# A change to a kernel

A Trainium2 kernel in Tile. Each change is traced through the code before it is run; then its result is given, and at the end why.

## The inputs

From the reference program:

~~~python
D_MODEL = 1024
BATCH = 1
SEQ = 1024
DEPTH = 1
GRID_W = 64
CTX_LEN = 256
N_MIXERS = 2
CONV_WIDTH = 3
GLA_HEADS = 4
GLA_DK_TOT = D_MODEL // 2
GLA_DV_TOT = D_MODEL
GLA_DK = GLA_DK_TOT // GLA_HEADS
GLA_DV = GLA_DV_TOT // GLA_HEADS
GLA_GATE_RANK = 16
GLA_TAU = 16.0
GLA_CHUNK = 64
D_FF = -(-8 * D_MODEL // (3 * 256)) * 256
N_ADA = 6
EPS = 1e-6
kernel_name = "hybrid_conv_gla_diffusion_trunk"
_drawn_inputs = setup_inputs
def setup_inputs(seed: int = 0) -> dict:
    key = jax.random.key(seed)
    ks = jax.random.split(key, 24)
    n_conv = (DEPTH + N_MIXERS - 1) // N_MIXERS
    n_gla = DEPTH // N_MIXERS
    nrm = lambda k, shape, s: jax.random.normal(k, shape, jnp.float32) * s
    d = D_MODEL
    return {
        "x": nrm(ks[0], (BATCH, SEQ, d), 1.0),
        "c": nrm(ks[1], (BATCH, d), 1.0),
        "ctx": nrm(ks[2], (BATCH, CTX_LEN, d), 1.0),
        "c_ctx": nrm(ks[3], (d,), 1.0),
        "ada_w": nrm(ks[4], (DEPTH, d, N_ADA * d), 0.5 * d ** -0.5),
        "ada_b": nrm(ks[5], (DEPTH, N_ADA * d), 0.01),
        "norm1_g": 1.0 + nrm(ks[6], (DEPTH, d), 0.02),
        "norm2_g": 1.0 + nrm(ks[7], (DEPTH, d), 0.02),
        "conv_w_in": nrm(ks[8], (n_conv, d, 3 * d), d ** -0.5),
        "conv_w": nrm(ks[9], (n_conv, CONV_WIDTH, d), CONV_WIDTH ** -0.5),
        "conv_w_out": nrm(ks[10], (n_conv, d, d), d ** -0.5),
        "gla_w_in": nrm(ks[11], (n_gla, d, 2 * GLA_DK_TOT + 2 * GLA_DV_TOT), d ** -0.5),
        "gla_b_r": nrm(ks[12], (n_gla, GLA_DV_TOT), 0.01),
        "gla_w_a1": nrm(ks[13], (n_gla, 2, d, GLA_GATE_RANK), d ** -0.5),
        "gla_w_a2": nrm(ks[14], (n_gla, 2, GLA_GATE_RANK, GLA_DK_TOT), GLA_GATE_RANK ** -0.5),
        "gla_b_a": nrm(ks[15], (n_gla, 2, GLA_DK_TOT), 0.01),
        "gla_norm_g": 1.0 + nrm(ks[16], (n_gla, GLA_DV), 0.02),
        "gla_w_out": nrm(ks[17], (n_gla, GLA_DV_TOT, d), GLA_DV_TOT ** -0.5),
        "ffn_w_in": nrm(ks[18], (DEPTH, d, 2 * D_FF), d ** -0.5),
        "ffn_w_out": nrm(ks[19], (DEPTH, D_FF, d), D_FF ** -0.5),
        "final_g": 1.0 + nrm(ks[20], (d,), 0.02),
    }
def setup_inputs(seed=0):
    import zlib
    import numpy as np
    out = dict(_drawn_inputs(seed))
    spreads = {}
    factors = {'ada_b': 3.418, 'norm1_g': 4.455, 'norm2_g': 34.029, 'final_g': 8.688}
    for name, (base, spread) in spreads.items():
        noise = np.random.default_rng([zlib.crc32(name.encode()), seed]).standard_normal(out[name].shape)
        drawn = base * np.exp(spread * noise) if base else spread * noise
        out[name] = __import__('jax').numpy.asarray(drawn.astype(out[name].dtype))
    for name, factor in factors.items():
        out[name] = (out[name] * factor).astype(out[name].dtype)
    return out
~~~

## The kernel

This version passes the check below.

~~~python
import itertools
from contextlib import ExitStack
import concourse.bass as bass
import concourse.tile as tile
from concourse import mybir
from concourse.masks import make_identity
from concourse._compat import with_exitstack
F32 = mybir.dt.float32
F32R = mybir.dt.float32r
AF = mybir.ActivationFunctionType
ALU = mybir.AluOpType
P = 128
H = 512
GRID_W = 64
EPS = 1e-6
TERMS = ((0, 0), (0, 1), (1, 0))
@with_exitstack
def trunk_kernel(ctx: ExitStack, tc: tile.TileContext, x, c, ada_w, ada_b, norm1_g, norm2_g,
                 conv_w_in, conv_w, conv_w_out, ffn_w_in, ffn_w_out, final_g, out):
    nc = tc.nc
    x, out = x[0], out[0]
    T, D = x.shape
    KD = D // P
    KH = KD // 2
    NT = T // P
    TH = H // P
    FF = ffn_w_out.shape[1]
    NF = FF // P
    FH = NF // 2
    ada_w = ada_w[0]
    conv_w_in, conv_w_out, conv_w = conv_w_in[0], conv_w_out[0], conv_w[0]
    ffn_w_in, ffn_w_out = ffn_w_in[0], ffn_w_out[0]
    cst = ctx.enter_context(tc.tile_pool(name="cst", bufs=1))
    sb = ctx.enter_context(tc.tile_pool(name="sb", bufs=1))
    dram = ctx.enter_context(tc.tile_pool(name="dram", bufs=1, space=bass.MemoryType.DRAM))
    psp = ctx.enter_context(tc.tile_pool(name="psp", bufs=8, space=bass.MemoryType.PSUM))
    def f(ap):
        return ap.bitcast(F32)
    def t_s(name, shape, dt=F32):
        return sb.tile(shape, dt, name=name, tag="s", bufs=32)
    def t_wop(name, shape):
        return sb.tile(shape, F32R, name=name, tag="wop", bufs=8)
    def t_wraw(name, shape):
        return sb.tile(shape, F32, name=name, tag="wraw", bufs=3)
    def t_T(name, shape):
        return sb.tile(shape, F32, name=name, tag="T", bufs=2)
    def t4(name):
        return sb.tile([P, D], F32, name=name, tag="t4", bufs=3)
    def t2(name):
        return sb.tile([P, H], F32, name=name, tag="t2", bufs=6)
    def tiny(name, n=1):
        return sb.tile([P, n], F32, name=name, tag="tiny", bufs=8)
    def bank(name):
        return psp.tile([P, H], F32, name=name, tag="ps")
    def split(hi, lo, raw):
        nc.scalar.copy(hi, raw)
        nc.vector.tensor_tensor(lo, raw, f(hi), op=ALU.subtract)
    def sub(o, a, b):
        nc.vector.tensor_tensor(o, a, b, op=ALU.subtract)
    def add(o, a, b):
        nc.vector.tensor_tensor(o, a, b, op=ALU.add)
    def mul(o, a, b):
        nc.vector.tensor_tensor(o, a, b, op=ALU.mult)
    ident = cst.tile([P, P], F32, name="ident")
    make_identity(nc, ident)
    ones = cst.tile([P, P], F32, name="ones")
    nc.gpsimd.memset(ones, 1.0)
    mhalf = cst.tile([P, 1], F32, name="mhalf")
    nc.gpsimd.memset(mhalf, -0.5)
    rows = t2("rows")[:, :P]
    nc.vector.memset(rows, 0.0)
    R_C, R_G1, R_G2, R_CW, R_AB = 0, KD, 2 * KD, 3 * KD, 6 * KD
    nc.sync.dma_start(rows[R_C:R_C + KD, :], c.rearrange("o (k p) -> (o k) p", p=P))
    nc.sync.dma_start(rows[R_AB:R_AB + 6 * KD, :], ada_b.rearrange("o (k p) -> (o k) p", p=P))
    nc.sync.dma_start(rows[R_G1:R_G1 + KD, :], norm1_g.rearrange("o (k p) -> (o k) p", p=P))
    nc.sync.dma_start(rows[R_G2:R_G2 + KD, :], norm2_g.rearrange("o (k p) -> (o k) p", p=P))
    nc.sync.dma_start(rows[R_CW:R_CW + 3 * KD, :], conv_w.rearrange("t (k p) -> (t k) p", p=P))
    cols_ps = bank("cols_ps")
    nc.tensor.transpose(cols_ps[:, :P], rows, ident)
    cols = cst.tile([P, P], F32, name="cols")
    nc.vector.tensor_copy(cols, cols_ps[:, :P])
    cs = cst.tile([P, KD], F32, name="cs")
    nc.scalar.activation(cs, cols[:, R_C:R_C + KD], AF.Silu)
    ab1 = cst.tile([P, 6 * KD], F32, name="ab1")
    nc.vector.tensor_scalar(ab1, cols[:, R_AB:R_AB + 6 * KD], 1.0, None, op0=ALU.add)
    aw = ada_w.rearrange("(k p) (j d) -> p k j d", p=P, j=6)
    ada_bufs = itertools.cycle([dict(tag="T", bufs=2), dict(tag="t4", bufs=3), dict(tag="t4", bufs=3),
                                dict(tag="T", bufs=2), dict(tag="t4", bufs=3)])
    def ada_sums(j0, nj, d0, w, name):
        acc = sb.tile([P, nj, w], F32, name=f"{name}_acc", tag="t2", bufs=6)
        kk = D // (nj * w)
        for k0 in range(0, KD, kk):
            raw = sb.tile([P, kk, nj, w], F32, name=f"{name}_w{k0}", **next(ada_bufs))
            for j in range(nj):
                nc.sync.dma_start(raw[:, :, j, :], aw[:, k0:k0 + kk, j0 + j, d0:d0 + w])
            for k in range(k0, k0 + kk):
                if k == 0:
                    nc.vector.tensor_scalar(acc, raw[:, 0], cs[:, 0:1], None, op0=ALU.mult)
                else:
                    nc.vector.scalar_tensor_tensor(acc, raw[:, k - k0], cs[:, k:k + 1], acc, op0=ALU.mult, op1=ALU.add)
        return acc
    scale1, shift1, scale2, shift2 = [cst.tile([P, KD], F32, name=n) for n in ("scale1", "shift1", "scale2", "shift2")]
    def ada_columns(acc, j0, d0, w, rg, scale, shift, name):
        for i in range(w // P):
            k = d0 // P + i
            ps = bank(f"{name}_ps{i}")
            nc.tensor.matmul(ps[:, 0:1], lhsT=acc[:, 0, i * P:(i + 1) * P], rhs=ones[:, 0:1], start=True, stop=True)
            nc.tensor.matmul(ps[:, 2:3], lhsT=acc[:, 1, i * P:(i + 1) * P], rhs=ones[:, 0:1], start=True, stop=True)
            nc.vector.tensor_scalar(scale[:, k:k + 1], ps[:, 2:3], ab1[:, (j0 + 1) * KD + k:(j0 + 1) * KD + k + 1],
                                    cols[:, rg + k:rg + k + 1], op0=ALU.add, op1=ALU.mult)
            bcol = R_AB + j0 * KD + k
            nc.vector.tensor_scalar(shift[:, k:k + 1], ps[:, 0:1], cols[:, bcol:bcol + 1], None, op0=ALU.add)
    def ada_row(acc, j, d0, row, name):
        ps = bank(f"{name}_ps")
        nc.tensor.matmul(ps[0:1, :], lhsT=ones[:, 0:1], rhs=acc[:, 0, :], start=True, stop=True)
        b = t2(f"{name}_b")
        nc.sync.dma_start(b[0:1, :], ada_b[0:1, j * D + d0:j * D + d0 + H])
        add(b[0:1, :], ps[0:1, :], b[0:1, :])
        nc.gpsimd.dma_start(row[:, d0:d0 + H], b[0:1, :])
    def rstd_of(sums, name):
        ms = tiny(f"{name}_ms")
        nc.vector.tensor_scalar(ms, sums, 1.0 / D, EPS, op0=ALU.mult, op1=ALU.add)
        r = tiny(f"{name}_r")
        nc.gpsimd.tensor_tensor(r, ms, mhalf, op=ALU.pow)
        return r
    def x_tiles(h):
        xn = []
        for t in range(h * TH, (h + 1) * TH):
            xt = t_s(f"x{t}", [P, D])
            last_load = nc.sync.dma_start(xt, x[t * P:(t + 1) * P, :])
            ss = tiny(f"x{t}_ss")
            xs = t4(f"xs{t}")
            nc.scalar.activation(xs, xt, AF.Square, accum_out=ss)
            r = rstd_of(ss, f"x{t}")
            nc.vector.tensor_scalar(xt, xt, r, None, op0=ALU.mult)
            xn.append(xt)
        return xn, last_load.ins
    def x_transposed(xn, k, h):
        ps = bank(f"xT{h}_{k}")
        for i in range(TH):
            nc.tensor.transpose(ps[:, i * P:(i + 1) * P], xn[i][:, k * P:(k + 1) * P], ident)
        return ps
    C0 = 2
    hT = [[t_s(f"hT{s}{k}", [P, T], F32R) for s in "hl"] for k in range(KD)]
    def modulate1(k, h, src, o):
        nc.scalar.activation(o, src, AF.Identity, scale=scale1[:, k:k + 1], bias=shift1[:, k:k + 1])
        hs = slice(h * H, (h + 1) * H)
        split(hT[k][0][:, hs], hT[k][1][:, hs], o)
    v = [[None, None] for _ in range(KH)]
    def convolve(ct, h, ps):
        hv, u, cv = [t2(f"{n}{ct}_{h}") for n in ("hv", "u", "cv")]
        nc.scalar.copy(hv, ps[0])
        mul(u, ps[1], hv)
        cw = [cols[:, R_CW + t * KD + ct:R_CW + t * KD + ct + 1] for t in range(3)]
        nc.scalar.mul(cv, u, cw[1])
        u3 = u.rearrange("p (r w) -> p r w", w=GRID_W)
        cv3 = cv.rearrange("p (r w) -> p r w", w=GRID_W)
        nc.vector.scalar_tensor_tensor(cv3[:, :, 1:], u3[:, :, :-1], cw[0], cv3[:, :, 1:], op0=ALU.mult, op1=ALU.add)
        nc.vector.scalar_tensor_tensor(cv3[:, :, :-1], u3[:, :, 1:], cw[2], cv3[:, :, :-1], op0=ALU.mult, op1=ALU.add)
        if ct % 2 == 0:
            v[ct // 2][h] = t_s(f"v{ct}_{h}", [P, 2, H])
        mul(v[ct // 2][h][:, ct % 2, :], ps[2], cv)
    def weights0(k):
        raw = t_wraw(f"w0r_{k}", [P, 3, C0 * P])
        nc.sync.dma_start(raw, conv_w_in[k * P:(k + 1) * P, :].rearrange("p (j n) -> p j n", j=3)[:, :, :C0 * P])
        w = [t_s(f"w0{s}_{k}", [P, 3, C0 * P], F32R) if k % 2 else t_wop(f"w0{s}_{k}", [P, 3, C0 * P]) for s in "hl"]
        split(*w, raw)
        return w
    def weights1(ct, j):
        c0 = j * D + ct * P
        raw = t_wraw(f"w1r_{ct}_{j}", [P, KD, P])
        last = nc.sync.dma_start(raw, conv_w_in[:, c0:c0 + P].rearrange("(k p) n -> p k n", p=P)).ins
        w = [t_wop(f"w1{s}_{ct}_{j}", [P, KD, P]) for s in "hl"]
        split(*w, raw)
        return w, last
    xn, _ = x_tiles(0)
    xT0 = [t_s(f"xT0_{k}", [P, 2, H]) for k in range(KH)]
    for k in range(KD):
        ps = x_transposed(xn, k, 0)
        nc.scalar.copy(xT0[k // 2][:, k % 2, :], ps)
    JS = (2, 1, 0)
    ps0 = {}
    w0 = []
    def term0(k, h):
        for ct in range(C0):
            for j in JS:
                if k == 0:
                    ps0[ct, j, h] = bank(f"u{ct}_{j}_{h}")
                for i, (wi, hi) in enumerate(TERMS):
                    nc.tensor.matmul(ps0[ct, j, h], lhsT=w0[k][wi][:, j, ct * P:(ct + 1) * P],
                                     rhs=hT[k][hi][:, h * H:(h + 1) * H],
                                     start=(k == 0 and i == 0), stop=(k == KD - 1 and i == 2))
    chunks = [(0, 1), (1, 1), (2, 2), (4, 2), (6, 2)]
    def columns1(k, n):
        acc = ada_sums(0, 2, k * P, n * P, f"ada_{k}")
        ada_columns(acc, 0, k * P, n * P, R_G1, scale1, shift1, f"ada_{k}")
    for k, n in chunks[:2]:
        columns1(k, n)
    for k in range(KD):
        w0.append(weights0(k))
        modulate1(k, 0, xT0[k // 2][:, k % 2, :], xT0[k // 2][:, k % 2, :])
        term0(k, 0)
        if k % 2 == 0 and k + 2 < KD:
            columns1(k + 2, 2)
    xn, last = x_tiles(1)
    for ct in range(C0):
        convolve(ct, 0, [ps0[ct, j, 0] for j in JS])
    for k in range(KD):
        ps = x_transposed(xn, k, 1)
        modulate1(k, 1, ps, t2(f"h1_{k}"))
    for k in range(KD):
        term0(k, 1)
    for ct in range(C0):
        convolve(ct, 1, [ps0[ct, j, 1] for j in JS])
    rows2 = [dram.tile([1, D], F32, name=f"g{n}_row") for n in (1, 2)]
    pending = []
    extra = [(2, 0), (2, 1), (3, 0), (3, 1), (3, 2), (3, 3), (5, 0), (5, 1)]
    per = {2: 2, 3: 1, 4: 1, 5: 2, 6: 1, 7: 1}
    def ada_finish():
        for acc, j, n in pending:
            if j == 3:
                ada_columns(acc, 3, n * 2 * P, 2 * P, R_G2, scale2, shift2, f"ada2_{n}")
            else:
                ada_row(acc, j, n * H, rows2[j == 5], f"g{j}_{n}")
        pending.clear()
    for ct in range(C0, KD):
        ws = []
        for j in JS:
            w, last = weights1(ct, j)
            ws.append(w)
        ps = [[bank(f"u{ct}_{j}_{h}") for h in range(2)] for j in JS]
        for j in range(3):
            for k in range(KD):
                for i, (wi, hi) in enumerate(TERMS):
                    for h in range(2):
                        mm = nc.tensor.matmul(ps[j][h], lhsT=ws[j][wi][:, k, :], rhs=hT[k][hi][:, h * H:(h + 1) * H],
                                              start=(k == 0 and i == 0), stop=(k == KD - 1 and i == 2))
        with tc.issue_after(mm.ins):
            ada_finish()
        for h in range(2):
            convolve(ct, h, [ps[j][h] for j in range(3)])
        for _ in range(per[ct]):
            j, n = extra.pop(0)
            with tc.issue_after(last):
                if j == 3:
                    acc = ada_sums(3, 2, n * 2 * P, 2 * P, f"ada2_{n}")
                else:
                    acc = ada_sums(j, 1, n * H, H, f"g{j}_{n}")
            pending.append((acc, j, n))
    wo = []
    for k in range(KD):
        raw = t_wraw(f"wor_{k}", [P, D])
        nc.sync.dma_start(raw, conv_w_out[k * P:(k + 1) * P, :])
        wo.append([t_s(f"wo{s}_{k}", [P, D], F32R) for s in "hl"])
        split(*wo[k], raw)
    g1 = t_T("g1", [P, D])
    nc.gpsimd.dma_start(g1, rows2[0].broadcast_to([P, D]))
    x1d = dram.tile([T, D], F32, name="x1d")
    h2 = [[None, None] for _ in range(KH)]
    A = {}
    def operand(name, kp, raw):
        A[name, kp] = [t_s(f"A{name}{s}{kp}", [P, 2, H], F32R) for s in "hl"]
        split(*A[name, kp], raw)
    def h2_of(t, xn):
        h, ts = t // TH, slice((t % TH) * P, (t % TH + 1) * P)
        for g in range(2):
            ps2 = bank(f"x1T{t}_{g}")
            for i in range(4):
                k = 4 * g + i
                nc.tensor.transpose(ps2[:, i * P:(i + 1) * P], xn[:, k * P:(k + 1) * P], ident)
            for i in range(4):
                k = 4 * g + i
                if t % TH == 0 and k % 2 == 0:
                    h2[k // 2][h] = t_s(f"h2_{k}_{h}", [P, 2, H])
                nc.vector.tensor_scalar(h2[k // 2][h][:, k % 2, ts], ps2[:, i * P:(i + 1) * P],
                                        scale2[:, k:k + 1], shift2[:, k:k + 1], op0=ALU.mult, op1=ALU.add)
    def v_tile(t):
        h, ts = t // TH, slice((t % TH) * P, (t % TH + 1) * P)
        vt = [t_wop(f"v{s}_t{t}", [P, KD, P]) for s in "hl"]
        for kp in range(KH):
            split(vt[0][:, 2 * kp:2 * kp + 2, :], vt[1][:, 2 * kp:2 * kp + 2, :], v[kp][h][:, :, ts])
        return vt
    vt = v_tile(0)
    xn = None
    for t in range(NT):
        vn = v_tile(t + 1) if t + 1 < NT else None
        xt = t4(f"xr{t}")
        nc.sync.dma_start(xt, x[t * P:(t + 1) * P, :])
        ys = [bank(f"y{t}_{n}") for n in range(2)]
        for k in range(KD):
            for n in range(2):
                for i, (vi, wi) in enumerate(TERMS):
                    mm = nc.tensor.matmul(ys[n], lhsT=vt[vi][:, k, :], rhs=wo[k][wi][:, n * H:(n + 1) * H],
                                          start=(k == 0 and i == 0), stop=(k == KD - 1 and i == 2))
        with tc.issue_after(mm.ins):
            if t == 0:
                ada_finish()
            else:
                h2_of(t - 1, xn)
        x1 = t4(f"x1_{t}")
        for n in range(2):
            ns = slice(n * H, (n + 1) * H)
            mul(x1[:, ns], ys[n], g1[:, ns])
            add(x1[:, ns], x1[:, ns], xt[:, ns])
        nc.gpsimd.dma_start(x1d[t * P:(t + 1) * P, :], x1)
        ss = tiny(f"x1_{t}_ss")
        xn = xt
        nc.scalar.activation(xn, x1, AF.Square, accum_out=ss)
        r = rstd_of(ss, f"x1_{t}")
        nc.scalar.mul(xn, x1, r)
        vt = vn
        if t == TH + 1:
            for kp in range(2):
                operand("11", kp, h2[kp][0])
    for kp in range(2):
        operand("12", kp, h2[kp + 2][0])
    def of(pair, which):
        return lambda wi, k: pair[wi][:, KH * which + k, :]
    class Pair:
        def __init__(self, ft):
            self.ft = ft
            self.raw = []
            for j in range(2):
                raw = t_wraw(f"w2r_{ft}_{j}", [P, KD, P])
                nc.sync.dma_start(raw, ffn_w_in[:, j * FF + ft * P:j * FF + (ft + 1) * P].rearrange("(k p) n -> p k n", p=P))
                self.raw.append(raw)
            self.wb = self.pair("b", self.raw[0])
            self.pa, self.pb, self.pc = [bank(f"p{n}_{ft}") for n in "abc"]
            self.w, self.started = {"P1": of(self.wb, 0), "P2": of(self.wb, 1)}, set()
        def pair(self, name, raw):
            w = [t_wop(f"B{name}{s}_{self.ft}", [P, KD, P]) for s in "hl"]
            split(*w, raw)
            return w
        def weights(self):
            b11, b21 = self.raw[0][:, :KH, :], self.raw[0][:, KH:, :]
            b12, b22 = self.raw[1][:, :KH, :], self.raw[1][:, KH:, :]
            ta, tb = [t_T(f"T{n}_{self.ft}", [P, 2, KH, P]) for n in "ab"]
            sub(ta[:, 0], b12, b11)
            sub(tb[:, 0], b22, ta[:, 0])
            sub(tb[:, 1], b21, tb[:, 0])
            wtb = self.pair("tb", tb.rearrange("p a k n -> p (a k) n"))
            sub(ta[:, 1], b22, b12)
            wta = self.pair("ta", ta.rearrange("p a k n -> p (a k) n"))
            w22 = t_wop(f"B22_{self.ft}", [P, 2, KH, P])
            split(w22[:, 0], w22[:, 1], b22)
            self.w |= {"P6": of(wtb, 0), "P4": of(wtb, 1), "P5": of(wta, 0), "P7": of(wta, 1),
                       "P3": lambda wi, k: w22[:, wi, k, :]}
        PLAN = {"P1": ("pa", "11", 0), "P2": ("pa", "12", 1), "P5": ("pc", "S1", 0), "P3": ("pc", "S4", 1),
                "P6": ("pb", "S2", 0), "P7": ("pb", "S3", 0), "P4": ("pb", "22", 1)}
        def product(self, name):
            into, aname, last = self.PLAN[name]
            ps, w = getattr(self, into), self.w[name]
            first = into not in self.started
            self.started.add(into)
            for kp in range(2):
                for kk in range(2):
                    for i, (wi, hi) in enumerate(TERMS):
                        nc.tensor.matmul(ps, lhsT=w(wi, 2 * kp + kk), rhs=A[aname, kp][hi][:, kk, :],
                                         start=(first and kp == 0 and kk == 0 and i == 0),
                                         stop=(kp == 1 and kk == 1 and i == 2),
                                         skip_group_check=not first)
            getattr(self, "after" + name)()
        def afterP1(self):
            self.e = t4(f"e_{self.ft}")
            nc.scalar.copy(self.e[:, :H], self.pa)
        def afterP2(self):
            self.sa = t2(f"sa_{self.ft}")
            nc.scalar.activation(self.sa, self.pa, AF.Silu)
        def afterP6(self):
            self.q = t2(f"q_{self.ft}")
            add(self.q, self.pb, self.e[:, :H])
        def afterP7(self):
            self.r = t2(f"r_{self.ft}")
            add(self.r, self.pb, self.e[:, :H])
            if "pc" in self.started:
                add(self.r, self.pc, self.r)
        def afterP5(self):
            if hasattr(self, "r"):
                add(self.r, self.pc, self.r)
        def afterP4(self):
            self.sc = t2(f"sc_{self.ft}")
            add(self.sc, self.pb, self.e[:, :H])
            nc.scalar.activation(self.sc, self.sc, AF.Silu)
        def afterP3(self):
            global akeep
            ft, up = self.ft, self.e[:, H:]
            add(up, self.pc, self.q)
            at = self.at = t_s(f"a_{ft}", [P, 2, H])
            mul(at[:, 1, :], self.r, self.sc)
            mul(at[:, 0, :], up, self.sa)
    ad = {n: dram.tile([FH, P, H], F32, name=f"ad_{n}") for n in ("11", "12", "22", "S1", "S2", "S3", "S4")}
    def spill(i, first, second):
        a, at = first.at, second.at
        nc.gpsimd.dma_start(ad["12"][i], at[:, 0, :])
        nc.gpsimd.dma_start(ad["22"][i], at[:, 1, :])
        sx, sy = t_s(f"asx_{i}", [P, 2, H]), t_s(f"asy_{i}", [P, 2, H])
        add(sx[:, 0, :], a[:, 1, :], at[:, 1, :])
        sub(sx[:, 1, :], sx[:, 0, :], a[:, 0, :])
        sub(sy[:, 0, :], a[:, 0, :], a[:, 1, :])
        sub(sy[:, 1, :], at[:, 0, :], sx[:, 1, :])
        nc.gpsimd.dma_start(ad["S1"][i], sx[:, 0, :])
        nc.gpsimd.dma_start(ad["S2"][i], sx[:, 1, :])
        nc.gpsimd.dma_start(ad["S3"][i], sy[:, 0, :])
        nc.gpsimd.dma_start(ad["S4"][i], sy[:, 1, :])
    two = [Pair(0), Pair(FH)]
    for name in ("P1", "P2"):
        two[0].product(name)
    h2_of(NT - 1, xn)
    for name in ("P1", "P2"):
        two[1].product(name)
    s1 = [t4(f"S1_{kp}").rearrange("p (k t) -> p k t", k=2) for kp in range(2)]
    two[0].weights()
    for kp in range(2):
        add(s1[kp], h2[kp][1], h2[kp + 2][1])
        operand("S1", kp, s1[kp])
    two[0].product("P5")
    two[1].weights()
    two[1].product("P5")
    for kp in range(2):
        sub(h2[kp][1], h2[kp][0], h2[kp][1])
        sub(h2[kp][0], s1[kp], h2[kp][0])
        operand("S2", kp, h2[kp][0])
    for p in two:
        p.product("P6")
    for kp in range(2):
        operand("S3", kp, h2[kp][1])
    for p in two:
        p.product("P7")
    for kp in range(2):
        operand("22", kp, h2[kp + 2][1])
    for p in two:
        p.product("P4")
    for kp in range(2):
        sub(h2[kp + 2][0], h2[kp + 2][0], h2[kp][0])
        operand("S4", kp, h2[kp + 2][0])
    for p in two:
        p.product("P3")
    nc.gpsimd.dma_start(ad["11"][0], two[0].at[:, 0, :])
    spill(0, *two)
    for i in range(1, FH):
        two = []
        for ft in (i, i + FH):
            p = Pair(ft)
            p.weights()
            for name in ("P1", "P6", "P2", "P7", "P5", "P4", "P3"):
                p.product(name)
            two.append(p)
            if ft == i:
                nc.gpsimd.dma_start(ad["11"][i], p.at[:, 0, :])
        spill(i, *two)
    ksteps = [(k, min(2, FH - k)) for k in range(0, FH, 2)]
    wq = {"11": (0, 0), "12": (0, 1), "21": (1, 0), "22": (1, 1)}
    def quarter(o, name, k, n):
        kh, nh = wq[name]
        r0 = (kh * FH + k) * P
        nc.sync.dma_start(o, ffn_w_out[r0:r0 + n * P, nh * H:(nh + 1) * H].rearrange("(k p) n -> p k n", p=P))
    tchain = {}
    def wsource(pname, k, n):
        def load(name, where=t_wraw):
            o = where(f"w3_{pname}_{name}_{k}", [P, 2, H])
            quarter(o[:, :n], name, k, n)
            return o[:, :n]
        if pname == "P1":
            return load("11")
        if pname == "P2":
            return load("21")
        if pname == "P3":
            return load("22")
        if pname == "P5":
            tchain[k] = load("12", t_s)
            sub(tchain[k], tchain[k], load("11"))
        elif pname == "P6":
            sub(tchain[k], load("22"), tchain[k])
        elif pname == "P4":
            sub(tchain[k], load("21"), tchain[k])
        else:
            o = load("22")
            sub(o, o, load("12"))
            return o
        return tchain[k]
    top, bot = [None] * TH, [None] * TH
    def finish(t, z):
        x1 = t4(f"x1r_{t}") if t >= TH else t_s(f"x1r_{t}", [P, D])
        nc.sync.dma_start(x1, x1d[t * P:(t + 1) * P, :])
        mul(z, z, g2)
        add(z, z, x1)
        s = tiny(f"z{t}_ss")
        nc.scalar.activation(x1, z, AF.Square, accum_out=s)
        r = rstd_of(s, f"z{t}")
        nc.vector.scalar_tensor_tensor(x1, z, r, fg, op0=ALU.mult, op1=ALU.mult)
        nc.sync.dma_start(out[t * P:(t + 1) * P, :], x1)
    L, R = slice(0, H), slice(H, D)
    def epilogue(pname, t, z):
        if pname == "P1":
            top[t] = t_s(f"top{t}", [P, D])
            nc.scalar.copy(top[t][:, L], z)
        elif pname == "P5":
            bot[t] = t_s(f"bot{t}", [P, D])
            nc.scalar.copy(bot[t][:, R], z)
        elif pname == "P6":
            add(top[t][:, R], z, top[t][:, L])
        elif pname == "P7":
            add(bot[t][:, L], z, top[t][:, R])
            add(top[t][:, R], top[t][:, R], bot[t][:, R])
            add(bot[t][:, R], bot[t][:, L], bot[t][:, R])
        elif pname == "P4":
            add(bot[t][:, L], z, bot[t][:, L])
            finish(t + TH, bot[t])
        elif pname == "P2":
            add(top[t][:, L], z, top[t][:, L])
        else:
            add(top[t][:, R], z, top[t][:, R])
            finish(t, top[t])
    done = None
    for pname, aname in (("P1", "11"), ("P5", "S1"), ("P6", "S2"), ("P7", "S3"), ("P4", "22"), ("P2", "12"), ("P3", "S4")):
        zs = [bank(f"z{pname}_{t}") for t in range(TH)]
        ops = []
        for k, n in ksteps:
            araw = t_s(f"a3_{pname}_{k}", [P, 2, H])
            last = nc.sync.dma_start(araw[:, :n], ad[aname][k:k + n].rearrange("k p t -> p k t")).ins
            ah, al = [t_s(f"a3{s}_{pname}_{k}", [P, 2, H], F32R) for s in "hl"]
            split(ah[:, :n], al[:, :n], araw[:, :n])
            wr = wsource(pname, k, n)
            wt = t_wop if pname != "P3" or k < 8 else (lambda name, shape: t_s(name, shape, F32R))
            wh, wl = [wt(f"w3{s}_{pname}_{k}", [P, 2, H]) for s in "hl"]
            split(wh[:, :n], wl[:, :n], wr)
            ops.append(((ah, al), (wh, wl)))
            if k == 2 and done:
                for t in range(TH):
                    with tc.issue_after(last):
                        epilogue(done[0], t, done[1][t])
            if pname == "P7" and k == 4:
                g2, fg = t_s("g2", [P, D]), t_s("fg", [P, D])
                with tc.issue_after(last):
                    nc.sync.dma_start(g2, rows2[1].broadcast_to([P, D]))
                    nc.sync.dma_start(fg, final_g.rearrange("(o d) -> o d", o=1).broadcast_to([P, D]))
        def steps(t, k):
            a, w = ops[k // 2]
            for i, (ai, wi) in enumerate(TERMS):
                nc.tensor.matmul(zs[t], lhsT=a[ai][:, k % 2, t * P:(t + 1) * P], rhs=w[wi][:, k % 2, :],
                                 start=(k == 0 and i == 0), stop=(k == FH - 1 and i == 2))
        if pname == "P3":
            for t in range(TH):
                for k in range(FH):
                    steps(t, k)
                epilogue(pname, t, zs[t])
        else:
            for k in range(FH):
                for t in range(TH):
                    steps(t, k)
        done = (pname, zs)
_INS = ["x", "c", "ada_w", "ada_b", "norm1_g", "norm2_g", "conv_w_in", "conv_w", "conv_w_out",
        "ffn_w_in", "ffn_w_out", "final_g"]
_OUTS = [((1, 1024, 1024), "float32")]
def kernel(**inputs):
    import numpy as _np
    import concourse.bacc as _bacc
    import concourse.tile as _tile
    from concourse import mybir as _mybir
    from concourse.bass_utils import run_bass_kernel_spmd as _run
    nc = _bacc.Bacc("TRN2", target_bir_lowering=False, num_devices=1)
    arrays, args = {}, []
    for name in _INS:
        a = _np.ascontiguousarray(inputs[name])
        arrays[f"in_{name}_dram"] = a
        args.append(nc.dram_tensor(f"in_{name}_dram", a.shape, _mybir.dt.from_np(a.dtype), kind="ExternalInput").ap())
    for i, (shape, dtype) in enumerate(_OUTS):
        dt = _mybir.dt.from_np(_np.dtype(dtype))
        args.append(nc.dram_tensor(f"out_{i}_dram", shape, dt, kind="ExternalOutput").ap())
    with _tile.TileContext(nc) as tc:
        trunk_kernel(tc, *args)
    r = _run(nc, [arrays], core_ids=[0])
    got = tuple(r.results[0][f"out_{i}_dram"] for i in range(len(_OUTS)))
    return got[0]
~~~

## The check

Each version is built for the chip and then run in the instruction-level simulator with its race detector on. The run must end, and the outputs must be finite and agree with the reference within bounds. A version can fail by a data race, a semaphore race, a deadlock, NaN or inf, wrong values, a read of memory that it has not written, or a refusal by the build. The simulator fills memory that was never written with NaN and refuses most reads of bytes that still belong to an earlier tile. Tile gives a tile its slot at its first write; tiles of one tag take their slots in the order in which the code first writes them, while other ready work may be reordered; a deadlock over slots is found when the kernel is built.

## Change 1, to the kernel above

~~~diff
--- before.py
+++ after.py
@@ -1,5 +1,5 @@
 import itertools
-from contextlib import ExitStack
+from contextlib import ExitStack, nullcontext
 import concourse.bass as bass
 import concourse.tile as tile
 from concourse import mybir
@@ -41,11 +41,9 @@
     def t_wop(name, shape):
         return sb.tile(shape, F32R, name=name, tag="wop", bufs=8)
     def t_wraw(name, shape):
-        return sb.tile(shape, F32, name=name, tag="wraw", bufs=3)
-    def t_T(name, shape):
-        return sb.tile(shape, F32, name=name, tag="T", bufs=2)
-    def t4(name):
-        return sb.tile([P, D], F32, name=name, tag="t4", bufs=3)
+        return sb.tile(shape, F32, name=name, tag="wraw", bufs=5)
+    def t4(name, shape=None):
+        return sb.tile(shape or [P, D], F32, name=name, tag="t4", bufs=3)
     def t2(name):
         return sb.tile([P, H], F32, name=name, tag="t2", bufs=6)
     def tiny(name, n=1):
@@ -63,7 +61,7 @@
         nc.vector.tensor_tensor(o, a, b, op=ALU.mult)
     ident = cst.tile([P, P], F32, name="ident")
     make_identity(nc, ident)
-    ones = cst.tile([P, P], F32, name="ones")
+    ones = cst.tile([P, 1], F32, name="ones")
     nc.gpsimd.memset(ones, 1.0)
     mhalf = cst.tile([P, 1], F32, name="mhalf")
     nc.gpsimd.memset(mhalf, -0.5)
@@ -84,13 +82,12 @@
     ab1 = cst.tile([P, 6 * KD], F32, name="ab1")
     nc.vector.tensor_scalar(ab1, cols[:, R_AB:R_AB + 6 * KD], 1.0, None, op0=ALU.add)
     aw = ada_w.rearrange("(k p) (j d) -> p k j d", p=P, j=6)
-    ada_bufs = itertools.cycle([dict(tag="T", bufs=2), dict(tag="t4", bufs=3), dict(tag="t4", bufs=3),
-                                dict(tag="T", bufs=2), dict(tag="t4", bufs=3)])
+    ada_bufs = itertools.cycle([t_wraw, t4, t4, t_wraw, t4])
     def ada_sums(j0, nj, d0, w, name):
         acc = sb.tile([P, nj, w], F32, name=f"{name}_acc", tag="t2", bufs=6)
         kk = D // (nj * w)
         for k0 in range(0, KD, kk):
-            raw = sb.tile([P, kk, nj, w], F32, name=f"{name}_w{k0}", **next(ada_bufs))
+            raw = next(ada_bufs)(f"{name}_w{k0}", [P, kk, nj, w])
             for j in range(nj):
                 nc.sync.dma_start(raw[:, :, j, :], aw[:, k0:k0 + kk, j0 + j, d0:d0 + w])
             for k in range(k0, k0 + kk):
@@ -187,9 +184,10 @@
                 if k == 0:
                     ps0[ct, j, h] = bank(f"u{ct}_{j}_{h}")
                 for i, (wi, hi) in enumerate(TERMS):
-                    nc.tensor.matmul(ps0[ct, j, h], lhsT=w0[k][wi][:, j, ct * P:(ct + 1) * P],
-                                     rhs=hT[k][hi][:, h * H:(h + 1) * H],
-                                     start=(k == 0 and i == 0), stop=(k == KD - 1 and i == 2))
+                    mm = nc.tensor.matmul(ps0[ct, j, h], lhsT=w0[k][wi][:, j, ct * P:(ct + 1) * P],
+                                          rhs=hT[k][hi][:, h * H:(h + 1) * H],
+                                          start=(k == 0 and i == 0), stop=(k == KD - 1 and i == 2))
+        return mm
     chunks = [(0, 1), (1, 1), (2, 2), (4, 2), (6, 2)]
     def columns1(k, n):
         acc = ada_sums(0, 2, k * P, n * P, f"ada_{k}")
@@ -199,15 +197,17 @@
     for k in range(KD):
         w0.append(weights0(k))
         modulate1(k, 0, xT0[k // 2][:, k % 2, :], xT0[k // 2][:, k % 2, :])
-        term0(k, 0)
+        mm = term0(k, 0)
         if k % 2 == 0 and k + 2 < KD:
             columns1(k + 2, 2)
-    xn, last = x_tiles(1)
+        if k == 4:
+            xn, last = x_tiles(1)
     for ct in range(C0):
         convolve(ct, 0, [ps0[ct, j, 0] for j in JS])
-    for k in range(KD):
-        ps = x_transposed(xn, k, 1)
-        modulate1(k, 1, ps, t2(f"h1_{k}"))
+    with tc.issue_after(mm.ins):
+        for k in range(KD):
+            ps = x_transposed(xn, k, 1)
+            modulate1(k, 1, ps, t2(f"h1_{k}"))
     for k in range(KD):
         term0(k, 1)
     for ct in range(C0):
@@ -253,7 +253,7 @@
         nc.sync.dma_start(raw, conv_w_out[k * P:(k + 1) * P, :])
         wo.append([t_s(f"wo{s}_{k}", [P, D], F32R) for s in "hl"])
         split(*wo[k], raw)
-    g1 = t_T("g1", [P, D])
+    g1 = t_wraw("g1", [P, D])
     nc.gpsimd.dma_start(g1, rows2[0].broadcast_to([P, D]))
     x1d = dram.tile([T, D], F32, name="x1d")
     h2 = [[None, None] for _ in range(KH)]
@@ -272,8 +272,11 @@
                 k = 4 * g + i
                 if t % TH == 0 and k % 2 == 0:
                     h2[k // 2][h] = t_s(f"h2_{k}_{h}", [P, 2, H])
-                nc.vector.tensor_scalar(h2[k // 2][h][:, k % 2, ts], ps2[:, i * P:(i + 1) * P],
-                                        scale2[:, k:k + 1], shift2[:, k:k + 1], op0=ALU.mult, op1=ALU.add)
+                o, src = h2[k // 2][h][:, k % 2, ts], ps2[:, i * P:(i + 1) * P]
+                if i % 2:
+                    nc.scalar.activation(o, src, AF.Identity, scale=scale2[:, k:k + 1], bias=shift2[:, k:k + 1])
+                else:
+                    nc.vector.tensor_scalar(o, src, scale2[:, k:k + 1], shift2[:, k:k + 1], op0=ALU.mult, op1=ALU.add)
     def v_tile(t):
         h, ts = t // TH, slice((t % TH) * P, (t % TH + 1) * P)
         vt = [t_wop(f"v{s}_t{t}", [P, KD, P]) for s in "hl"]
@@ -287,26 +290,32 @@
         xt = t4(f"xr{t}")
         nc.sync.dma_start(xt, x[t * P:(t + 1) * P, :])
         ys = [bank(f"y{t}_{n}") for n in range(2)]
-        for k in range(KD):
-            for n in range(2):
-                for i, (vi, wi) in enumerate(TERMS):
-                    mm = nc.tensor.matmul(ys[n], lhsT=vt[vi][:, k, :], rhs=wo[k][wi][:, n * H:(n + 1) * H],
-                                          start=(k == 0 and i == 0), stop=(k == KD - 1 and i == 2))
-        with tc.issue_after(mm.ins):
-            if t == 0:
-                ada_finish()
-            else:
-                h2_of(t - 1, xn)
+        steps = [(k, n) for k in range(KD) for n in range(2)]
+        for at, (k, n) in enumerate(steps):
+            for i, (vi, wi) in enumerate(TERMS):
+                mm = nc.tensor.matmul(ys[n], lhsT=vt[vi][:, k, :], rhs=wo[k][wi][:, n * H:(n + 1) * H],
+                                      start=(k == 0 and i == 0), stop=(k == KD - 1 and i == 2))
+            if at == 9:
+                with tc.issue_after(mm.ins):
+                    if t == 0:
+                        ada_finish()
+                    else:
+                        h2_of(t - 1, xn)
         x1 = t4(f"x1_{t}")
+        ss = [tiny(f"x1_{t}_ss{n}") for n in range(2)]
+        xn = xt
         for n in range(2):
             ns = slice(n * H, (n + 1) * H)
             mul(x1[:, ns], ys[n], g1[:, ns])
             add(x1[:, ns], x1[:, ns], xt[:, ns])
+            if t == NT - 1:
+                nc.scalar.activation(xn[:, ns], x1[:, ns], AF.Square, accum_out=ss[n])
+        if t == NT - 1:
+            add(ss[0], ss[0], ss[1])
+        else:
+            nc.scalar.activation(xn, x1, AF.Square, accum_out=ss[0])
         nc.gpsimd.dma_start(x1d[t * P:(t + 1) * P, :], x1)
-        ss = tiny(f"x1_{t}_ss")
-        xn = xt
-        nc.scalar.activation(xn, x1, AF.Square, accum_out=ss)
-        r = rstd_of(ss, f"x1_{t}")
+        r = rstd_of(ss[0], f"x1_{t}")
         nc.scalar.mul(xn, x1, r)
         vt = vn
         if t == TH + 1:
@@ -314,48 +323,42 @@
                 operand("11", kp, h2[kp][0])
     for kp in range(2):
         operand("12", kp, h2[kp + 2][0])
-    def of(pair, which):
-        return lambda wi, k: pair[wi][:, KH * which + k, :]
     class Pair:
         def __init__(self, ft):
-            self.ft = ft
+            self.ft, self.w, self.started = ft, {}, set()
             self.raw = []
             for j in range(2):
                 raw = t_wraw(f"w2r_{ft}_{j}", [P, KD, P])
                 nc.sync.dma_start(raw, ffn_w_in[:, j * FF + ft * P:j * FF + (ft + 1) * P].rearrange("(k p) n -> p k n", p=P))
                 self.raw.append(raw)
-            self.wb = self.pair("b", self.raw[0])
+            self.weight("P1", self.raw[0][:, :KH, :])
+            self.weight("P2", self.raw[0][:, KH:, :])
             self.pa, self.pb, self.pc = [bank(f"p{n}_{ft}") for n in "abc"]
-            self.w, self.started = {"P1": of(self.wb, 0), "P2": of(self.wb, 1)}, set()
-        def pair(self, name, raw):
-            w = [t_wop(f"B{name}{s}_{self.ft}", [P, KD, P]) for s in "hl"]
-            split(*w, raw)
-            return w
-        def weights(self):
-            b11, b21 = self.raw[0][:, :KH, :], self.raw[0][:, KH:, :]
-            b12, b22 = self.raw[1][:, :KH, :], self.raw[1][:, KH:, :]
-            ta, tb = [t_T(f"T{n}_{self.ft}", [P, 2, KH, P]) for n in "ab"]
-            sub(ta[:, 0], b12, b11)
-            sub(tb[:, 0], b22, ta[:, 0])
-            sub(tb[:, 1], b21, tb[:, 0])
-            wtb = self.pair("tb", tb.rearrange("p a k n -> p (a k) n"))
-            sub(ta[:, 1], b22, b12)
-            wta = self.pair("ta", ta.rearrange("p a k n -> p (a k) n"))
-            w22 = t_wop(f"B22_{self.ft}", [P, 2, KH, P])
-            split(w22[:, 0], w22[:, 1], b22)
-            self.w |= {"P6": of(wtb, 0), "P4": of(wtb, 1), "P5": of(wta, 0), "P7": of(wta, 1),
-                       "P3": lambda wi, k: w22[:, wi, k, :]}
-        PLAN = {"P1": ("pa", "11", 0), "P2": ("pa", "12", 1), "P5": ("pc", "S1", 0), "P3": ("pc", "S4", 1),
-                "P6": ("pb", "S2", 0), "P7": ("pb", "S3", 0), "P4": ("pb", "22", 1)}
+        def weight(self, name, raw, tile=t_wop):
+            w = self.w[name] = tile(f"B{name}_{self.ft}", [P, 2, KH, P])
+            split(w[:, 0], w[:, 1], raw)
+        def weights(self, tile=t_wop):
+            (b11, b21), (b12, b22) = [(raw[:, :KH, :], raw[:, KH:, :]) for raw in self.raw]
+            self.weight("P3", b22)
+            sub(b11, b12, b11)
+            self.weight("P5", b11, tile)
+            sub(b12, b22, b12)
+            sub(b22, b22, b11)
+            self.weight("P6", b22, tile)
+            self.weight("P7", b12, tile)
+            sub(b21, b21, b22)
+            self.weight("P4", b21, tile)
+        PLAN = {"P1": ("pa", "11"), "P2": ("pa", "12"), "P5": ("pc", "S1"), "P3": ("pc", "S4"),
+                "P6": ("pb", "S2"), "P7": ("pb", "S3"), "P4": ("pb", "22")}
         def product(self, name):
-            into, aname, last = self.PLAN[name]
+            into, aname = self.PLAN[name]
             ps, w = getattr(self, into), self.w[name]
             first = into not in self.started
             self.started.add(into)
             for kp in range(2):
                 for kk in range(2):
                     for i, (wi, hi) in enumerate(TERMS):
-                        nc.tensor.matmul(ps, lhsT=w(wi, 2 * kp + kk), rhs=A[aname, kp][hi][:, kk, :],
+                        nc.tensor.matmul(ps, lhsT=w[:, wi, 2 * kp + kk, :], rhs=A[aname, kp][hi][:, kk, :],
                                          start=(first and kp == 0 and kk == 0 and i == 0),
                                          stop=(kp == 1 and kk == 1 and i == 2),
                                          skip_group_check=not first)
@@ -382,7 +385,6 @@
             add(self.sc, self.pb, self.e[:, :H])
             nc.scalar.activation(self.sc, self.sc, AF.Silu)
         def afterP3(self):
-            global akeep
             ft, up = self.ft, self.e[:, H:]
             add(up, self.pc, self.q)
             at = self.at = t_s(f"a_{ft}", [P, 2, H])
@@ -393,6 +395,7 @@
         a, at = first.at, second.at
         nc.gpsimd.dma_start(ad["12"][i], at[:, 0, :])
         nc.gpsimd.dma_start(ad["22"][i], at[:, 1, :])
+        yield
         sx, sy = t_s(f"asx_{i}", [P, 2, H]), t_s(f"asy_{i}", [P, 2, H])
         add(sx[:, 0, :], a[:, 1, :], at[:, 1, :])
         sub(sx[:, 1, :], sx[:, 0, :], a[:, 0, :])
@@ -403,19 +406,21 @@
         nc.gpsimd.dma_start(ad["S3"][i], sy[:, 0, :])
         nc.gpsimd.dma_start(ad["S4"][i], sy[:, 1, :])
     two = [Pair(0), Pair(FH)]
-    for name in ("P1", "P2"):
-        two[0].product(name)
+    for p in two:
+        p.weights(lambda name, shape: t_s(name, shape, F32R))
+    three = two + [Pair(1)]
+    two[0].product("P1")
+    two[1].product("P1")
     h2_of(NT - 1, xn)
-    for name in ("P1", "P2"):
-        two[1].product(name)
-    s1 = [t4(f"S1_{kp}").rearrange("p (k t) -> p k t", k=2) for kp in range(2)]
-    two[0].weights()
+    three[2].product("P1")
+    for p in three:
+        p.product("P2")
+    s1 = [t_wraw(f"S1_{kp}", [P, 2, H]) for kp in range(2)]
     for kp in range(2):
         add(s1[kp], h2[kp][1], h2[kp + 2][1])
         operand("S1", kp, s1[kp])
-    two[0].product("P5")
-    two[1].weights()
-    two[1].product("P5")
+    for p in two:
+        p.product("P5")
     for kp in range(2):
         sub(h2[kp][1], h2[kp][0], h2[kp][1])
         sub(h2[kp][0], s1[kp], h2[kp][0])
@@ -436,59 +441,91 @@
     for p in two:
         p.product("P3")
     nc.gpsimd.dma_start(ad["11"][0], two[0].at[:, 0, :])
-    spill(0, *two)
+    for _ in spill(0, *two):
+        pass
     for i in range(1, FH):
         two = []
         for ft in (i, i + FH):
-            p = Pair(ft)
+            p = three[2] if ft == 1 else Pair(ft)
             p.weights()
             for name in ("P1", "P6", "P2", "P7", "P5", "P4", "P3"):
-                p.product(name)
+                if ft != 1 or name not in ("P1", "P2"):
+                    p.product(name)
             two.append(p)
             if ft == i:
                 nc.gpsimd.dma_start(ad["11"][i], p.at[:, 0, :])
-        spill(i, *two)
+        last_spill = spill(i, *two)
+        for _ in last_spill:
+            if i == FH - 1:
+                break
+    queued = []
+    def load(o, src):
+        with tc.issue_after(queued[-1]) if queued else nullcontext():
+            queued.append(nc.sync.dma_start(o, src).ins)
     ksteps = [(k, min(2, FH - k)) for k in range(0, FH, 2)]
     wq = {"11": (0, 0), "12": (0, 1), "21": (1, 0), "22": (1, 1)}
     def quarter(o, name, k, n):
         kh, nh = wq[name]
         r0 = (kh * FH + k) * P
-        nc.sync.dma_start(o, ffn_w_out[r0:r0 + n * P, nh * H:(nh + 1) * H].rearrange("(k p) n -> p k n", p=P))
+        load(o, ffn_w_out[r0:r0 + n * P, nh * H:(nh + 1) * H].rearrange("(k p) n -> p k n", p=P))
     tchain = {}
     def wsource(pname, k, n):
-        def load(name, where=t_wraw):
+        def part(name, where=t_wraw):
             o = where(f"w3_{pname}_{name}_{k}", [P, 2, H])
             quarter(o[:, :n], name, k, n)
             return o[:, :n]
         if pname == "P1":
-            return load("11")
+            return part("11")
         if pname == "P2":
-            return load("21")
+            return part("21")
         if pname == "P3":
-            return load("22")
+            return part("22")
         if pname == "P5":
-            tchain[k] = load("12", t_s)
-            sub(tchain[k], tchain[k], load("11"))
+            tchain[k] = part("12", t_s)
+            sub(tchain[k], tchain[k], part("11"))
         elif pname == "P6":
-            sub(tchain[k], load("22"), tchain[k])
+            sub(tchain[k], part("22"), tchain[k])
         elif pname == "P4":
-            sub(tchain[k], load("21"), tchain[k])
+            sub(tchain[k], part("21"), tchain[k])
         else:
-            o = load("22")
-            sub(o, o, load("12"))
+            o = part("22")
+            sub(o, o, part("12"))
             return o
         return tchain[k]
     top, bot = [None] * TH, [None] * TH
     def finish(t, z):
-        x1 = t4(f"x1r_{t}") if t >= TH else t_s(f"x1r_{t}", [P, D])
-        nc.sync.dma_start(x1, x1d[t * P:(t + 1) * P, :])
+        x1 = t_s(f"x1r_{t}", [P, D])
+        load(x1, x1d[t * P:(t + 1) * P, :])
         mul(z, z, g2)
         add(z, z, x1)
         s = tiny(f"z{t}_ss")
         nc.scalar.activation(x1, z, AF.Square, accum_out=s)
         r = rstd_of(s, f"z{t}")
         nc.vector.scalar_tensor_tensor(x1, z, r, fg, op0=ALU.mult, op1=ALU.mult)
-        nc.sync.dma_start(out[t * P:(t + 1) * P, :], x1)
+        nc.scalar.dma_start(out[t * P:(t + 1) * P, :], x1)
+    ssl = {}
+    def before(t):
+        z = top[t]
+        x1 = t_s(f"x1r_{t}", [P, D])
+        load(x1, x1d[t * P:(t + 1) * P, :])
+        mul(z, z, g2)
+        add(z, z, x1)
+        ssl[t] = tiny(f"z{t}_ssl")
+        nc.scalar.activation(x1[:, L], z[:, L], AF.Square, accum_out=ssl[t])
+        mul(z[:, L], z[:, L], fg[:, L])
+    def after(t, ps):
+        z = top[t]
+        p = t2(f"zr{t}")
+        mul(p, ps, g2[:, R])
+        add(z[:, R], z[:, R], p)
+        s = tiny(f"z{t}_ss")
+        nc.scalar.activation(p, z[:, R], AF.Square, accum_out=s)
+        add(s, s, ssl[t])
+        r = rstd_of(s, f"z{t}")
+        nc.vector.scalar_tensor_tensor(z[:, R], z[:, R], r, fg[:, R], op0=ALU.mult, op1=ALU.mult)
+        nc.scalar.mul(z[:, L], z[:, L], r)
+        nc.sync.dma_start(out[t * P:(t + 1) * P, R], z[:, R])
+        nc.scalar.dma_start(out[t * P:(t + 1) * P, L], z[:, L])
     L, R = slice(0, H), slice(H, D)
     def epilogue(pname, t, z):
         if pname == "P1":
@@ -508,46 +545,60 @@
             finish(t + TH, bot[t])
         elif pname == "P2":
             add(top[t][:, L], z, top[t][:, L])
+            before(t)
         else:
-            add(top[t][:, R], z, top[t][:, R])
-            finish(t, top[t])
+            after(t, z)
     done = None
     for pname, aname in (("P1", "11"), ("P5", "S1"), ("P6", "S2"), ("P7", "S3"), ("P4", "22"), ("P2", "12"), ("P3", "S4")):
         zs = [bank(f"z{pname}_{t}") for t in range(TH)]
         ops = []
-        for k, n in ksteps:
-            araw = t_s(f"a3_{pname}_{k}", [P, 2, H])
-            last = nc.sync.dma_start(araw[:, :n], ad[aname][k:k + n].rearrange("k p t -> p k t")).ins
-            ah, al = [t_s(f"a3{s}_{pname}_{k}", [P, 2, H], F32R) for s in "hl"]
-            split(ah[:, :n], al[:, :n], araw[:, :n])
+        def weights3(k, n):
             wr = wsource(pname, k, n)
             wt = t_wop if pname != "P3" or k < 8 else (lambda name, shape: t_s(name, shape, F32R))
-            wh, wl = [wt(f"w3{s}_{pname}_{k}", [P, 2, H]) for s in "hl"]
-            split(wh[:, :n], wl[:, :n], wr)
-            ops.append(((ah, al), (wh, wl)))
-            if k == 2 and done:
-                for t in range(TH):
-                    with tc.issue_after(last):
-                        epilogue(done[0], t, done[1][t])
+            w = [wt(f"w3{s}_{pname}_{k}", [P, 2, H])[:, :n] for s in "hl"]
+            nc.scalar.copy(w[0], wr)
+            return w, wr
+        def tokens3(k, n):
+            hi, lo = [t_s(f"a3{s}_{pname}_{k}", [P, 2, H], F32R)[:, :n] for s in "hl"]
+            load(f(lo), ad[aname][k:k + n].rearrange("k p t -> p k t"))
+            nc.scalar.copy(hi, f(lo))
+            return (hi, lo), f(lo)
+        def low(k):
+            for (hi, lo), raw in ops[k // 2]:
+                sub(lo, raw, f(hi))
+        def steps(t, k):
+            (a, _), (w, _) = ops[k // 2]
+            for i, (ai, wi) in enumerate(TERMS):
+                mm = nc.tensor.matmul(zs[t], lhsT=a[ai][:, k % 2, t * P:(t + 1) * P], rhs=w[wi][:, k % 2, :],
+                                      start=(k == 0 and i == 0), stop=(k == FH - 1 and i == 2))
+            return mm.ins
+        early = {k: weights3(k, n) for k, n in ksteps[:2]} if pname == "P1" else {}
+        group = TH if pname != "P3" else TH - 1
+        for k, n in ksteps:
+            ops.append((tokens3(k, n), early.get(k) or weights3(k, n)))
+            if k >= 2:
+                low(k - 2)
+                for _ in last_spill:
+                    pass
+                for kk in range(k - 2, k):
+                    for t in range(group):
+                        steps(t, kk)
+                if done and k // 2 - 1 < TH:
+                    epilogue(done[0], k // 2 - 1, done[1][k // 2 - 1])
             if pname == "P7" and k == 4:
                 g2, fg = t_s("g2", [P, D]), t_s("fg", [P, D])
-                with tc.issue_after(last):
-                    nc.sync.dma_start(g2, rows2[1].broadcast_to([P, D]))
-                    nc.sync.dma_start(fg, final_g.rearrange("(o d) -> o d", o=1).broadcast_to([P, D]))
-        def steps(t, k):
-            a, w = ops[k // 2]
-            for i, (ai, wi) in enumerate(TERMS):
-                nc.tensor.matmul(zs[t], lhsT=a[ai][:, k % 2, t * P:(t + 1) * P], rhs=w[wi][:, k % 2, :],
-                                 start=(k == 0 and i == 0), stop=(k == FH - 1 and i == 2))
+                load(g2, rows2[1].broadcast_to([P, D]))
+                load(fg, final_g.rearrange("(o d) -> o d", o=1).broadcast_to([P, D]))
+        low(FH - 1)
+        for t in range(group):
+            mm = steps(t, FH - 1)
         if pname == "P3":
-            for t in range(TH):
+            for t in range(group):
+                epilogue(pname, t, zs[t])
+            with tc.issue_after(mm):
                 for k in range(FH):
-                    steps(t, k)
-                epilogue(pname, t, zs[t])
-        else:
-            for k in range(FH):
-                for t in range(TH):
-                    steps(t, k)
+                    steps(TH - 1, k)
+            epilogue(pname, TH - 1, zs[TH - 1])
         done = (pname, zs)
 _INS = ["x", "c", "ada_w", "ada_b", "norm1_g", "norm2_g", "conv_w_in", "conv_w", "conv_w_out",
         "ffn_w_in", "ffn_w_out", "final_g"]
~~~

### Trace

**Step 1. Hunks in order.**
- `nullcontext` import.
- `wraw` 3→5 slots; tag `T` (2 slots) gone; `t4` takes a shape; `ones` is `[P, 1]`; `ada_bufs` cycles `t_wraw`/`t4`.
- `term0` returns its last matmul; `x_tiles(1)` moves to k == 4; half-1 transposes sit under `issue_after(mm.ins)`.
- `g1` moves to `wraw`; `h2_of` uses ScalarE for odd i.
- Output-projection loop flattened, `h2_of` hooked at step 9; `ss` becomes two tinies.
- `Pair` packs hi and lo in one tile, with differences made in place; startup weights go in tag `s`; a third pair starts early; `S1` goes in `wraw`.
- `spill` becomes a generator.
- Last phase: chained `load`, in-place token splits, delayed `low`, spread epilogues, `before`/`after`, and t = 3 of P3 last.

**Step 2. Space.** `wraw` plus `T` was 12 + 8 KiB and is now 20 KiB. `ones` shrinks. The total does not grow. Every read of `ones` is `ones[:, 0:1]`, so the narrower shape suffices.

**Step 3. Tag `s` with `x_tiles(1)` early.** At k = 4: hT 10, odd w0 4, xT0 at most 4, new x 4, giving 22. By k = 7: hT 16, w0 8, x 4, xT0 at most 4, giving 32 of 32. Half-1 transposes wait for `term0(7, 0)`, whose tiles all fit without freeing x4..x7. PSUM holds 6 `ps0` banks plus 2 for the transposes. No cycle arises.

**Step 4. Projection loop.** `ys` take two banks before step 9, and the two `x1T` banks follow. At t = 7 each half of `xt` is read by `add` before Square overwrites it, and `add(ss[0], ss[0], ss[1])` joins the sums. For t < 7, `ss[1]` is never written; since a slot comes at first write, it should take none. In `h2_of`, the first write of each h2 tile is still even i, on VectorE. ScalarE and VectorE both read bank `ps2`; the Trainium skill's PSUM page makes simultaneous access to one bank and quadrant an error, but both name the same tile, whose same-bank accesses Tile serializes.

**Step 5. Weight algebra.** P3 = b22 is split first. Then `sub(b11, b12, b11)` is P5 = b12−b11; `sub(b12, b22, b12)` is P7; `sub(b22, b22, b11)` is P6 = b22−P5; `sub(b21, b21, b22)` is P4 = b21−P6. These equal the old ta and tb. P1 and P2 were split in the constructor, before the overwrites.

**Step 6. Startup slots.** `wop`: P1, P2 for pairs 0 and 11, P3 twice, then P1, P2 for pair 1, exactly 8. `wraw`: four raws finish in `weights` before pair 1's two, and S1 adds two, giving 4 of 5. `t4`: e_0 takes the third slot, e_11 takes x1_7's, and e_1 takes xr7's after `h2_of(NT-1)`, which precedes its P1. Banks: pa_0, pa_11, two x1T, pa_1, then pc and pb twice; Pair 1's pb and pc are not yet written, so nine are never held.

**Step 7. Tag `s` at startup.** After "12": wo 16, h2 8, A 8 = 32, with v gone at t = 6. The wo tiles leave with t = 7's matmuls. Weights 8 make 24; S1 28; S2 32, less P5's 2, so 30; S3 after P6: 28+4 = 32. "22": P7's 2 and `h2[kp][1]`'s 2 leave, then 28+4 = 32. S4: "22" frees 2 → 30, kp 0 → 32, its last uses of h2[2][0] and h2[0][0] free 2, kp 1 → 32. It fits exactly.

**Step 8. Does tag `t2` deadlock?** Live: sa_0, sa_11, sa_1, q_0, q_11, r_0 = 6. r_11 is seventh, and sa_1 stays until i = 1. What can free one? `add(up, self.pc, self.q)` of pair 0 needs P3(0). That needs pc_0 read by r_0 (done), operand S4, and P3's weight. By step 7, S4 fits even if P4(11) has not run. "22" needs P7(11)'s weights free; that product waits for q_11's read, not r_11. So P3(0) is ready and may be scheduled ahead; no `issue_after` ties it. q_0 frees for r_11. Then P4(11) and P3(11) run, q_11 frees for sc_0, and `mul(at[:, 1, :], self.r, self.sc)` frees r_0 and sc_0 for sc_11. First writes stay in order r_11, sc_0, sc_11. The old code already had eight such tiles over six slots and needed the same overtaking; here each needed link has been followed separately.

**Step 9. Regular pairs.** Seven `wop` tiles per pair fit eight. For ft = 1, P1 and P2 are skipped and `e`, `sa` exist. At i = 10 the loop breaks at `yield` while `last_spill` keeps the generator; `for _ in last_spill` resumes it in P1 at k = 2, before P5 reads `ad["S1"]`. P1 reads only `ad["11"]`, already stored.

**Step 10. Final passes.** FH = 11, so ksteps are k = 0,2,4,6,8 with n = 2 and k = 10 with n = 1. First trip: tokens(0), early weights. k = 2: `low(0)`, steps 0 and 1. k = 10: `low(8)`, steps 8, 9; then `low(10)` and step 10 with stop. Each lo is subtracted before its matmul. `load(f(lo), …)` lands raw, `copy(hi, f(lo))` reads it, and `sub(lo, raw, f(hi))` overwrites it with F32R output. Raw `wr` lives until `low`; P7 holds at most o_{k-2}, o_k and the "12" part, 3 of 5. `tchain` changes only in the next pass.

**Step 11. Banks and the load chain.** Old zs leave at k = 2..8 through the four epilogues, so two generations use 8 banks. Loads are chained in code order. Could a load wait for a slot freed only behind a later load? P2 pass: top 4, bot 4, g2/fg 2, few tokens. P3: 12 tokens, 4 weights, top 4, 2 constants, 22 plus x1r; `wop` is exactly 8. Code-order demand always fits, so the chain advances. g2 and fg load in P7, before `finish` in the P2 pass.

**Step 12. Split finish.** `before` forms topR·g2+x1; `after` adds ps·g2R. The L square sum precedes the fg multiply; both halves get r and fg once. Tinies: four ssl plus s, ms, r = 7 of 8. For t = 3, `before(3)` runs at k = 8 and `after(3)` follows its own 11 steps; its rows are written by both output DMAs.

**Step 13. Weighing.** No stale read, wrong index or excess slot survives. The riskiest new access is the `t2` write of r_11 with sa_1 held; `add(up, self.pc, self.q)` of pair 0, reachable without r_11, closes it. Lesser doubts are the unwritten `ss[1]` and the F32 DMA into an F32R tile, whose last writer is the F32R `sub`. The forecast is a pass.

Verdict before the run: it passes the check (chance of passing: 80 in 100).

### Result

The version passed the check.

## Why change 1 passed

A near version deadlocked:

~~~text
DeadlockException: Deadlock detected!
Tile AS3l1_3261 (needed by I-3263, InstTensorTensor from kernel.py::55) is waiting for a slot of tag 's' of pool 'sb' (bufs=32); all of that tag's slots are held by A11h0_2812, A11h1_2816, A11l0_2813, A11l1_2817, A12h0_3000, A12h1_3004, A12l0_3001, A12l1_3005, AS1h0_3183, AS1h1_3188, AS1l0_3184, AS1l1_3189, AS2h0_3218, AS2h1_3224, AS2l0_3219, AS2l1_3225, AS3h0_3256, AS3h1_3260, AS3l0_3257, Bt0h_0_3044, Bt0h_11_3059, Bt0l_0_3045, Bt0l_11_3060, Bt1h_0_3048, Bt1h_11_3063, Bt1l_0_3049, Bt1l_11_3064, h2_2_1_2766, h2_4_0_2394, h2_4_1_2774, h2_6_0_2397, h2_6_1_2777.
[cut]
~~~

From that version to this one (the hunks that bear on the fault; 4 others are left out):

~~~diff
--- before.py
+++ after.py
@@ -324,9 +324,7 @@
     for kp in range(2):
         operand("12", kp, h2[kp + 2][0])
-    def of(pair, which):
-        return lambda wi, k: pair[wi][:, KH * which + k, :]
     class Pair:
         def __init__(self, ft):
-            self.ft = ft
+            self.ft, self.w, self.started = ft, {}, set()
             self.raw = []
             for j in range(2):
@@ -334,26 +332,25 @@
                 nc.sync.dma_start(raw, ffn_w_in[:, j * FF + ft * P:j * FF + (ft + 1) * P].rearrange("(k p) n -> p k n", p=P))
                 self.raw.append(raw)
-            self.wb = self.pair("b", self.raw[0])
+            self.weight("P1", self.raw[0][:, :KH, :])
+            self.weight("P2", self.raw[0][:, KH:, :])
             self.pa, self.pb, self.pc = [bank(f"p{n}_{ft}") for n in "abc"]
-            self.w, self.started = {"P1": of(self.wb, 0), "P2": of(self.wb, 1)}, set()
-        def pair(self, name, raw, tile=t_wop):
-            w = [tile(f"B{name}{s}_{self.ft}", [P, KD, P]) for s in "hl"]
-            split(*w, raw)
-            return w
+        def weight(self, name, raw, tile=t_wop):
+            w = self.w[name] = tile(f"B{name}_{self.ft}", [P, 2, KH, P])
+            split(w[:, 0], w[:, 1], raw)
         def weights(self, tile=t_wop):
             (b11, b21), (b12, b22) = [(raw[:, :KH, :], raw[:, KH:, :]) for raw in self.raw]
-            w22 = t_wop(f"B22_{self.ft}", [P, 2, KH, P])
-            split(w22[:, 0], w22[:, 1], b22)
+            self.weight("P3", b22)
             sub(b11, b12, b11)
+            self.weight("P5", b11, tile)
             sub(b12, b22, b12)
             sub(b22, b22, b11)
+            self.weight("P6", b22, tile)
+            self.weight("P7", b12, tile)
             sub(b21, b21, b22)
-            w0, w1 = self.pair("t0", self.raw[0], tile), self.pair("t1", self.raw[1], tile)
-            self.w |= {"P5": of(w0, 0), "P4": of(w0, 1), "P7": of(w1, 0), "P6": of(w1, 1),
-                       "P3": lambda wi, k: w22[:, wi, k, :]}
-        PLAN = {"P1": ("pa", "11", 0), "P2": ("pa", "12", 1), "P5": ("pc", "S1", 0), "P3": ("pc", "S4", 1),
-                "P6": ("pb", "S2", 0), "P7": ("pb", "S3", 0), "P4": ("pb", "22", 1)}
+            self.weight("P4", b21, tile)
+        PLAN = {"P1": ("pa", "11"), "P2": ("pa", "12"), "P5": ("pc", "S1"), "P3": ("pc", "S4"),
+                "P6": ("pb", "S2"), "P7": ("pb", "S3"), "P4": ("pb", "22")}
         def product(self, name):
-            into, aname, last = self.PLAN[name]
+            into, aname = self.PLAN[name]
             ps, w = getattr(self, into), self.w[name]
             first = into not in self.started
@@ -362,5 +359,5 @@
                 for kk in range(2):
                     for i, (wi, hi) in enumerate(TERMS):
-                        nc.tensor.matmul(ps, lhsT=w(wi, 2 * kp + kk), rhs=A[aname, kp][hi][:, kk, :],
+                        nc.tensor.matmul(ps, lhsT=w[:, wi, 2 * kp + kk, :], rhs=A[aname, kp][hi][:, kk, :],
                                          start=(first and kp == 0 and kk == 0 and i == 0),
                                          stop=(kp == 1 and kk == 1 and i == 2),
~~~

The tightest place is tag `s` at startup: 32 slots, with all `A` operands kept for later pairs while weights and `h2` tiles leave.

The near version packed two products in each weight pair: `self.w |= {"P5": of(w0, 0), "P4": of(w0, 1), "P7": of(w1, 0), "P6": of(w1, 1),`. Its message lists 19 `A` tiles, eight `Bt` tiles and five `h2` tiles: 32 held, with `AS3l1_3261` the 33rd. `Bt0` had served P5 but waited for P4, and `Bt1` had served P6 but waited for P7. P7 needs that S3 tile and P4 comes behind it. `h2_2_1` is itself a source of the blocked subtraction. Nothing could leave.

`w = self.w[name] = tile(f"B{name}_{self.ft}", [P, 2, KH, P])` gives each product its own tile, hi and lo together. The total is still eight at the start, but P5's two leave before S2 and P6's two before S3. At the same write only four weight tiles (P7, P4 for two pairs) remain, so the message's set would need 29, not 33. In code order, with two more `h2` tiles still held, that write needs 31; "22" also peaks at 31, and S4 at 29, or at 31 if neither P4 has run yet.

The rule, from the message and the check's text: a first write needs a free slot of its tag, and a slot frees only after its tile's last use.

The trace in hindsight. The forecast was right. Step 7 decided it, with step 5 supplying the one-tile-per-product split. Its conclusion holds, but four of its peaks are one too high. The counts run 24, 28, 26 after P5, 30, 28 after P6, then 31 with S3, because `h2[0][1]` leaves before kp 1 is written (the message no longer lists `h2_0_1`); 28 after P7, 31 with "22" for the same reason, and 30. S4 reaches 31 twice only if neither P4 has run; in code order P4's two tiles leave first and S4 peaks at 29. Step 8's remark that "22" needs P7(11)'s weights free is false too: with that one tile still held, "22" peaks at 32 and fits. Neither error changes the forecast.

Step 11 rested on an assertion, "Code-order demand always fits": only the P3 pass was added up (12 + 4 + 4 + 2 = 22). Step 4 guessed that the unwritten `ss[1]` takes no slot, and step 13 left the F32 DMA into an F32R tile open. The pass settles these for the build and the simulator; a chip was not run. It also shows that the `t2` overtaking of step 8, or some equivalent order, was found.

To carry over. When operands for several products share a tile in a nearly full tag, count the slots at each new first write, keeping each shared tile until the last product that reads it; a split of equal total size can change the result.
